# A change to a kernel

A Trainium2 kernel in raw Bass. Each change is traced through the code before it is run; then its result is given, and at the end why.

## The inputs

From the reference program:

~~~python
D_MODEL = 1024
BATCH = 1
SEQ = 256
DEPTH = 2
GRID_W = 64
CTX_LEN = 256
N_EVEN = (DEPTH + 1) // 2
N_ODD = DEPTH // 2
N_MOD = 6
A_HEAD_DIM = 64
A_WIDTH = D_MODEL // 2
A_HEADS = A_WIDTH // A_HEAD_DIM
DECAY_RANK = 64
ICLR_RANK = 64
GATE_RANK = 128
DECAY_SCALE = math.exp(-0.5)
GN_EPS = 64e-5
A_PROJ = 3 * A_WIDTH + 2 * DECAY_RANK + 2 * ICLR_RANK + GATE_RANK
A_SPLITS = (A_WIDTH, 2 * A_WIDTH, 3 * A_WIDTH,
            3 * A_WIDTH + DECAY_RANK, 3 * A_WIDTH + 2 * DECAY_RANK,
            3 * A_WIDTH + 2 * DECAY_RANK + ICLR_RANK, 3 * A_WIDTH + 2 * DECAY_RANK + 2 * ICLR_RANK)
B_WIDTH = D_MODEL // 2
B_BLOCK_DIM = 64
B_BLOCKS = B_WIDTH // B_BLOCK_DIM
CONV_W = 4
LRU_C = 8.0
EVEN_PROJ = A_PROJ + 2 * B_WIDTH
EVEN_MIX = A_WIDTH + B_WIDTH
C_QK_DIM = 64
C_V_DIM = 2 * C_QK_DIM
C_HEADS = D_MODEL // C_V_DIM
C_WIDTH = C_HEADS * C_V_DIM
Q_BLOCK = 128
ROPE_BASE = 10000.0
N_KEYS = 128
N_EXPERTS = N_KEYS * N_KEYS
PEER_HEADS = 8
PEER_QDIM = 256
~~~

The reference program's inputs, by name, type and shape:

~~~text
x: float32 [1, 256, 1024]
c: float32 [1, 1024]
ctx: float32 [1, 256, 1024]
c_ctx: float32 [1024]
w_mod: float32 [2, 1024, 6144]
b_mod: float32 [2, 6144]
even_w_in: float32 [1, 1024, 2944]
even_mu: float32 [1, 1920]
even_w_out: float32 [1, 1024, 1024]
rwkv_w0: float32 [1, 2, 512]
rwkv_w_up: float32 [1, 2, 64, 512]
rwkv_a0: float32 [1, 2, 512]
rwkv_a_up: float32 [1, 2, 64, 512]
rwkv_g_up: float32 [1, 128, 512]
rwkv_k_k: float32 [1, 512]
rwkv_k_a: float32 [1, 512]
rwkv_r_k: float32 [1, 8, 64]
rwkv_ln_w: float32 [1, 512]
rwkv_ln_b: float32 [1, 512]
lru_conv_w: float32 [1, 4, 512]
lru_conv_b: float32 [1, 512]
lru_wa: float32 [1, 2, 8, 64, 64]
lru_ba: float32 [1, 2, 512]
lru_wx: float32 [1, 2, 8, 64, 64]
lru_bx: float32 [1, 2, 512]
lru_lam: float32 [1, 2, 512]
attn_w_qkv: float32 [1, 1024, 3072]
attn_q_g: float32 [1, 64]
attn_k_g: float32 [1, 64]
attn_lam_q1: float32 [1, 64]
attn_lam_k1: float32 [1, 64]
attn_lam_q2: float32 [1, 64]
attn_lam_k2: float32 [1, 64]
attn_sub_g: float32 [1, 128]
attn_w_o: float32 [1, 1024, 1024]
peer_w_q: float32 [2, 1024, 2048]
peer_keys: float32 [2, 2, 128, 128]
peer_u: float32 [2, 16384, 1024]
peer_v: float32 [2, 16384, 1024]
~~~

## The kernel

This version passes the check below. Parts that the changes do not touch are left out, as marked.

~~~python
import math
from contextlib import ExitStack
import numpy as np
import concourse.bass as bass
from concourse import mybir
F32 = mybir.dt.float32
U32 = mybir.dt.uint32
ALU = mybir.AluOpType
ACT = mybir.ActivationFunctionType
AX = mybir.AxisListType.X
P = 128
D = 1024
KD = D // P
# ... lines 14 to 17 left out
HD = 64
# ... lines 19 to 23 left out
MOD_CHUNKS = 6 * D // 512
FIRST_CHUNKS = 2 * D // 512
GROUPS = 4
# ... lines 27 to 37 left out
TOPK = 16
NKEYS = 128
LAM_INIT = 0.8 - 0.6 * math.exp(-0.3)
SHIFT1, SCALE1, GATE1, SHIFT2, SCALE2, GATE2 = range(6)
ROPE_BASE = 10000.0
class Chain:
    def __init__(self, eng, sem):
        self.eng, self.sem, self.n = eng, sem, 0
    def __call__(self, ins):
        ins.then_inc(self.sem, 1)
        self.n = self.n + 1
        self.eng.wait_ge(self.sem, self.n)
# ... lines 50 to 56 left out
    def sb(self, name, shape, dt=F32):
        return self.stack.enter_context(self.nc.sbuf_tensor(f"{name}_{Phase.made}", shape, dt))
    def sems(self, *names):
        new = [self.nc.alloc_semaphore(f"{n}_{Phase.made}") for n in names]
        self.handles += new
        return new
# ... lines 63 to 76 left out
    seen = np.stack([np.concatenate([t < j, t <= j], 1), np.concatenate([t > j, t >= j], 1)], 1)
# ... lines 78 to 101 left out
def modulation(nc, a, ident, X, scol, sel, z, zT, wring, spare, modcol, load_next):
    HALVES, RING = 2 * FIRST_CHUNKS, MOD_RING
    TURN = 4
# ... lines 105 to 110 left out
        scolz = spare[:, 2, 0:32 * KD].rearrange("p (k c) -> p k c", k=KD)
        ss = ph.sb("ss", [P, TILES])
        ps = ph.ps
        c_in, sel_in, b_in, scol_zero, scol_done, tanh_done, half_done, silu_done, part_mm, acc_done, sums_mm, row_done, col_mm, col_done = ph.sems(
            "c_in", "sel_in", "b_in", "scol_zero", "scol_done", "tanh_done", "half_done", "silu_done", "part_mm", "acc_done", "sums_mm", "row_done", "col_mm", "col_done")
# ... lines 116 to 122 left out
            def _(sp):
                sp.dma_start(cin[:], a["cvec"]).then_inc(c_in, 16)
                for t in range(TILES):
                    sp.dma_start(X[:, t], a["x_tok"][t]).then_inc(x_in[t], 16)
                sp.dma_start(sel[:], a["c_sel"]).then_inc(sel_in, 16)
                sp.dma_start(ident[:], a["c_ident"]).then_inc(ident_in, 16)
                for i in range(HALVES):
                    if i >= RING:
                        sp.wait_ge(part_mm, i - RING + 1)
                    k0 = GROUPS * (i % 2)
                    sp.dma_start(wring[:, i % RING], a["w_mod"][0, i // 2, :, k0:k0 + GROUPS]).then_inc(w_in[i % RING], 16)
                    if i == RING - 1:
                        for seg in range(2):
                            sp.dma_start(brow[seg:seg + 1], a["b_mod"][:, 0, 0:2 * D]).then_inc(b_in, 16)
                load_next(sp)
# ... lines 138 to 249 left out
def groups(nc, bank, scol, weight, ks):
    for i, k in enumerate(ks):
        g = 32 * (k % GROUPS)
        m = nc.tensor.matmul(bank[g:g + 32], scol[:, k], weight[:, i], start=(k < GROUPS), stop=(k >= KD - GROUPS))
    return m
LRU_CHUNKS = [(0, c) for c in range(FIRST_CHUNKS, MOD_CHUNKS)]
LATE_CHUNKS = MOD_CHUNKS - FIRST_CHUNKS
def keep_busy(nc, bank, ident, rhs, count):
    for _ in range(count):
# ... lines 259 to 262 left out
def plus_one(n):
    return 1.0 if n // 2 in (SCALE1, SCALE2) else 0.0
def row_of(mod, layer, seg, part):
    return mod[layer, seg, part * D:(part + 1) * D].partition_broadcast(P)
def project_and_recur(nc, a, ident, zT, paR, rkv, kk, low, xb, gateF, wmod, wmod_in, wring, w_in, gw, gcol, gate_in,
                      yT, mod, scol, sel, rows, row_out):
    RING, PADS, BANKS, SEGW, SLOTS, HALF_RING = IN_RING, 3, 3, SEG + 4, len(row_out), 2
# ... lines 270 to 287 left out
        scolz = ph.sb("scolz", [P, KD, 32])
# ... lines 289 to 293 left out
        ps = ph.ps
        turn_mm, turned, ss_done, std_done = ph.sems("turn_mm", "turned", "ss_done", "std_done")
        c_in, mm_done, evac_done, pad_used, own, zero_done = ph.sems(
            "c_in", "mm_done", "evac_done", "pad_used", "prj_dve", "zero_done")
        scol_zero, scol_ready, part_mm, acc_done, sums_mm, row_done = ph.sems(
            "scol_zero", "scol_ready", "part_mm", "acc_done", "sums_mm", "row_done")
# ... lines 300 to 305 left out
            def _(sp):
                sp.dma_start(cw[:], a["conv"]).then_inc(c_in, 16)
                sp.dma_start(mu[:, 0], a["mu"]).then_inc(c_in, 16)
                sp.dma_start(k_k[:], a["rows"][:, 0]).then_inc(c_in, 16)
                sp.dma_start(gcol[:], a["gate_c"]).then_inc(gc_in, 16)
                for i in range(RING, IN_CHUNKS):
                    sp.wait_ge(mm_done, i - RING + 1)
                    sp.dma_start(wring[:, i % RING], a["w_in"][IN_ORDER[i]]).then_inc(w_in[i % RING], 16)
                    if i == RING:
                        sp.dma_start(gw[:], a["gate_w"]).then_inc(gw_in, 16)
# ... lines 316 to 538 left out
def rwkv_scan(nc, a, ident, low, rkv, kk, O, KT, rows_out):
    UNITS = [(0, 0), (1, 1), (0, 1), (1, 0), (0, 2), (1, 3), (0, 3), (1, 2)]
    NU = len(UNITS)
    seen_tile = {}
    for n, (_, t) in enumerate(UNITS):
        seen_tile.setdefault(t, n)
    with Phase(nc) as ph:
        tri = ph.sb("tri", [P, 2, P])
        ends_w = ph.sb("ends_w", [P, 2, 2])
        seen = ph.sb("seen", [P, 2, 2 * P])
        level = ph.sb("level", [P, 2, LEVELS - 1, HD], U32)
        eyes = ph.sb("eyes", [P, HD])
# ... lines 551 to 568 left out
        T = ph.sb("T", [P, HEADS, HD])
        TT = ph.sb("TT", [P, HEADS, HD])
        TTf = ph.sb("TTf", [P, 2, HEADS, P])
        X = ph.sb("X", [P, HEADS, HD])
# ... lines 573 to 577 left out
        S = ph.sb("S", [P, 2, PAIRS, HD])
        S0 = ph.sb("S0", [P, PAIRS, HD])
        ps = ph.ps
# ... lines 581 to 605 left out
        with nc.Block() as block:
            @block.sync
            def _(sp):
                sp.dma_start(up[:], a["up"]).then_inc(up_in, 16)
                for dst, src in ((tri[:], a["c_tri"]), (k_a[:], a["rows"][:, 1]), (ends_w[:], a["c_ends"]), (seen[:], a["c_seen"]),
                                 (level[:], a["c_level"])):
                    sp.dma_start(dst, src).then_inc(c_in, 16)
                for done in rows_out:
                    sp.wait_ge(done, 16 * (len(LRU_CHUNKS) // len(rows_out)))
# ... lines 615 to 646 left out
                def scores(n, side, banks, ready, pair):
                    for h in (2 * pair, 2 * pair + 1):
                        i = 2 * (h // 4) + h % 2
                        m = nc.tensor.matmul(ps[:, banks[i], place(h):place(h) + 256], side[half(h), n % 2, pair], qrF[half(h), n % 2, pair],
                                             start=True, stop=True)
                        if pair % 2:
                            m.then_inc(ready, 1)
# ... lines 654 to 895 left out
            def _(dve):
# ... lines 897 to 931 left out
                for n, (d, t) in enumerate(UNITS):
# ... lines 933 to 948 left out
                    def turn_off_blocks(g):
                        dve.wait_ge(y_done, 2 * (LEVELS * n + LEVELS - 2) + g + 1)
                        for lo in (0, HD):
                            at = lambda x: slice(lo + x.start, lo + x.stop)
                            r, c = (slice(HD // 2, HD), slice(0, HD // 2))[::1 - 2 * d]
                            ins = nc.vector.transpose(TT[at(c), 4 * g:4 * g + 4, r], T[at(r), 4 * g:4 * g + 4, c])
# ... lines 955 to 1013 left out
def rwkv_finish(nc, a, ident, low, rkv, O, KT, yT, modcol, scol, sel):
    with Phase(nc) as ph:
# ... lines 1016 to 1026 left out
        scolz = ph.sb("scolz", [P, KD, 32])
# ... lines 1028 to 1030 left out
        scol_zero, scol_ready, o_read, part_mm, acc_done, rsum_mm, rsum_done, row_done, b_in, col_mm, col_done, row_own = ph.sems(
            "scol_zero", "scol_ready", "o_read", "part_mm", "acc_done", "rsum_mm", "rsum_done", "row_done", "b_in", "col_mm", "col_done", "row_own")
        ps = ph.ps
        shift_in, sq_done, sum_done, gt_done = ph.sems("shift_in", "sq_done", "sum_done", "gt_done")
        c_in, th_done, sg_done, o_mm, g_mm, var_done, std_done, rk_done, bonus_done, tr_mm, ev_done, own, pool_own = ph.sems(
# ... lines 1036 to 1041 left out
        with nc.Block() as block:
            @block.sync
            def _(sp):
                sp.dma_start(rows[:], a["rows"][:, 2:4]).then_inc(c_in, 16)
                sp.dma_start(g_up[:], a["g_up"]).then_inc(c_in, 16)
                for i in range(HALVES):
                    k0 = GROUPS * (i % 2)
                    sp.dma_start(wmod[:, i], a["w_mod"][1, i // 2, :, k0:k0 + GROUPS]).then_inc(wmod_in[i], 16)
                sp.dma_start(shift[:], a["rows"][0, 4].rearrange("(c p) -> p c", p=P), allow_slow_non_contiguous=True).then_inc(shift_in, 16)
                for seg in range(2):
                    sp.dma_start(brow[seg:seg + 1], a["b_mod"][:, 1, 0:2 * D]).then_inc(b_in, 16)
            @block.scalar
            def _(act):
                nc.scalar.activation(sg[:], low[:, GD], ACT.Tanh, scale=0.5).then_inc(th_done, 1)
                act.wait_ge(o_read, 1)
                nc.scalar.activation(sq[:], O[:], ACT.Square).then_inc(sq_done, 1)
                for c in range(4):
                    act.wait_ge(g_mm, c + 1)
                    nc.scalar.activation(gT[:, c], ps[:, c], ACT.Copy).then_inc(gt_done, 1)
                act.wait_ge(var_done, 1)
                nc.scalar.activation(st[:], st[:], ACT.Sqrt).then_inc(std_done, 1)
                for n in range(FIRST_CHUNKS):
                    act.wait_ge(part_mm, 2 * n + 2)
                    if n >= 2:
                        act.wait_ge(rsum_mm, n - 1)
                    nc.scalar.activation(acc[:, n % 2], ps[:, 4 + n % 2], ACT.Copy).then_inc(acc_done, 1)
                    act.wait_ge(rsum_mm, n + 1)
                    nc.scalar.activation(row_[:, n], ps[0:2, 6 + n % 2], ACT.Copy).then_inc(rsum_done, 1)
            @block.gpsimd
            def _(pool):
                step = Chain(pool, pool_own)
                pool.wait_ge(c_in, 32)
                step(nc.gpsimd.tensor_tensor(KT[:], KT[:], rkv[:, 0], ALU.mult))
                nc.gpsimd.tensor_tensor(KT[:], KT[:], row(0), ALU.mult).then_inc(rk_done, 1)
                pool.wait_ge(b_in, 32)
                rstep = Chain(pool, row_own)
                for n in range(FIRST_CHUNKS):
                    if plus_one(n):
                        rstep(nc.gpsimd.tensor_scalar(brow[:, n], brow[:, n], plus_one(n), None, ALU.add))
                for n in range(FIRST_CHUNKS):
                    pool.wait_ge(rsum_done, n + 1)
                    nc.gpsimd.tensor_tensor(row_[:, n], row_[:, n], brow[:, n], ALU.add).then_inc(row_done, 1)
            @block.vector
            def _(dve):
# ... lines 1086 to 1120 left out
            def _(pe):
# ... lines 1122 to 1149 left out
def out_and_experts(nc, a, layer, ident, tiles, weight, yT, X, mod, home, ahead=None, after=None):
    RING, DIAGS, AHEAD = 8, 4, 2
# ... lines 1152 to 1159 left out
    NU = len(tiles) * HEADS
# ... lines 1161 to 1164 left out
    HALF = P // 2
# ... lines 1166 to 1169 left out
    with Phase(nc) as ph:
        h, scores, ring, w_q, bc, hcur, gate, sums, qT = home
# ... lines 1172 to 1175 left out
        diag = ph.sb("diag", [P, DIAGS, HALF])
        eyes = ph.sb("eyes", [P, HALF])
# ... lines 1178 to 1184 left out
        at = ph.sb("at", [P, 2, TOPK], U32)
# ... lines 1186 to 1195 left out
        weights = ph.sb("weights", [P, NU + 1, TOPK])
# ... lines 1197 to 1202 stand in the diff
        k_in, wf_in, wq0_in, wq1_in, g2_in = ph.sems("k_in", "wf_in", "wq0_in", "wq1_in", "g2_in")
        g1_in, bc_in = ph.sems("g1_first", "g1_second"), ph.sems("bc_first", "bc_second")
        wq_in = (wq0_in, wq1_in)
        w_in = ahead[1] if ahead else ph.sems(*[f"wout_in{k}" for k in range(KD)])
        proj_mm, ps_read, x_done, ss_done, mean_done, std_done, h_done, tr_mm, ev_done, table_done, out_own = ph.sems(
            "proj_mm", "ps_read", "x_done", "ss_done", "mean_done", "std_done", "h_done", "tr_mm", "ev_done", "table_done", "out_own")
        (c_in, routed, max_done, exp_done, dot_done, gelu_done, diag_done, mm_done, out_done, h_ready, added, route_own, unit_own,
         tile_own, pad_done) = ph.sems(
            "c_in", "routed", "max_done", "exp_done", "dot_done", "gelu_done", "diag_done", "mm_done", "out_done", "h_ready", "added",
            "route_own", "unit_own", "tile_own", "pad_done")
        row_in = ph.sems(*[f"row_in{i}" for i in range(RING)])
        eyes_done, = ph.sems("eyes_done")
# ... lines 1215 to 1217 left out
        with nc.Block() as block:
            @block.sync
            def _(sp):
# ... lines 1221 to 1245 left out
            def _(pool):
                for n in range(NU):
                    pool.wait_ge(routed, n + 1)
                    for j in range(TOPK):
                        s = n * TOPK + j
                        if s == RING - 1:
                            pool.wait_ge(q_mm, 2 * AHEAD)
                        if s >= RING:
                            pool.wait_ge(mm_done, DIAGS + s - RING + 1)
                        nc.gpsimd.indirect_dma_start(
                            ring[:, s % RING], None, uv, bass.IndirectOffsetOnAxis(ap=experts[:, n, j:j + 1], axis=0)
                        ).then_inc(row_in[s % RING], 16)
                if after:
                    nxt.gpsimd(pool)
            @block.scalar
            def _(act):
# ... lines 1262 to 1264 left out
                def copy_query(slot, m, t0):
# ... lines 1266 to 1268 left out
                    nc.scalar.activation(qT[:, m, t0 * P:N], q_bank(m)[:, t0 * P:N], ACT.Copy).then_inc(q_done, 1)
                def copy_scores(slot, m, t0):
                    act.wait_ge(s_mm, slot * 2 + m + 1)
                    head = slot - HEADS if t0 else slot
                    if tiles == list(range(tiles[0], tiles[0] + NT)):
                        nc.scalar.activation(by_head[:, t0:NT, bass.ds(head, 1), m],
                                             s_bank(m)[:, t0 * P:N].rearrange("p (t h n) -> p t h n", t=NT - t0, h=1),
                                             ACT.Copy).then_inc(s_done, 1)
                        return
                    for i, n in [run for run in runs if run[0] >= t0]:
# ... lines 1279 to 1284 stand in the diff
                            nxt.scalar_row(act, (n - LAST) * TOPK + j)
                        if j == EXP_AT and n_routes(n):
                            act.wait_ge(max_done, n + 2)
                            nc.scalar.activation(ex[:], best[:], ACT.Exp, bias=nmax[:], accum_out=total[:]).then_inc(exp_done, 1)
# ... lines 1289 to 1295 stand in the diff
                    return after is not None and isinstance(n, int) and n >= LAST
                def n_routes(n):
                    return not (n_is_last(n) and n == NU - 1)
                def next_h(i):
                    nc.scalar.activation(hcur[:].unsqueeze(1), h[:, bass.ds(i, 1)], ACT.Copy).then_inc(h_ready, 1)
                def tile_end(i):
                    act.wait_ge(dot_done, (i + 1) * (HEADS * TOPK))
                    next_h(i + 1)
                    act.wait_ge(mm_done, (i + 1) * (HEADS * TOPK) + DIAGS)
                    if not (isinstance(i, int) and i == 0):
                        act.wait_ge(added, i)
                    nc.scalar.activation(sums[upper, 0:512], ps[upper, 0], ACT.Copy)
                    nc.scalar.activation(sums[upper, 512:D], ps[lower, 0], ACT.Copy)
# ... lines 1309 to 1334 left out
                nc.scalar.activation(ex[:], best[:], ACT.Exp, bias=nmax[:], accum_out=total[:]).then_inc(exp_done, 1)
                turned(1)
                for j in range(TOPK):
                    if NT > 2 and j == FIRST_QUERY:
                        root(2)
                    if j == EXP_AT:
# ... lines 1341 to 1345 left out
                        nc.scalar.activation(ex[:], best[:], ACT.Exp, bias=nmax[:], accum_out=total[:]).then_inc(exp_done, 1)
# ... lines 1347 to 1353 stand in the diff
                    unit(n, n + AHEAD)
# ... lines 1355 to 1371 left out
            def _(pe):
# ... lines 1373 to 1480 left out
            def _(dve):
# ... lines 1482 to 1485 left out
                def route_part(step, n, part, scored=None):
# ... lines 1487 to 1513 left out
                    if part == 6:
                        step(tt(hot[:], hl[:].unsqueeze(3).broadcast_to([P, 2, TOPK, TOPK]),
                                iota[:].unsqueeze(1).unsqueeze(1).broadcast_to([P, 2, TOPK, TOPK]), ALU.is_equal))
                        step(tt(hot[:], hot[:], at[:].unsqueeze(2).broadcast_to([P, 2, TOPK, TOPK]), ALU.mult))
                        step(nc.vector.tensor_reduce(sel[:], hot[:], AX, ALU.add))
# ... lines 1519 to 1521 left out
                    if part == 9:
# ... lines 1523 to 1533 stand in the diff
                ostep = Chain(dve, out_own)
                tt(eyes[:], ident[:, upper], ident[:, lower], ALU.add).then_inc(eyes_done, 1)
# ... lines 1536 to 1556 left out
                dve.wait_ge(c_in, 16)
                dve.wait_ge(table_done, 1)
                dve.sem_clear(route_own)
                first = Chain(dve, route_own)
# ... lines 1561 to 1563 left out
                norm(1)
                route_part(first, 0, 9)
# ... lines 1566 to 1573 stand in the diff
                            out(2 if j == FIRST_QUERY else 3)
                            norm(2 if j == FIRST_QUERY else 3)
                        dve.wait_ge(row_in[j % RING], (n * (TOPK // RING) + j // RING + 1) * 16)
# ... lines 1577 to 1593 stand in the diff
                    if i == 0:
                        dve.wait_ge(g2_in, 16 * len(SEGS))
                    if i == NT - 1:
                        g = gate[:, seg_of(i)]
                        dve.wait_ge(added, i)
                        dve.wait_ge(mm_done, NU * TOPK + DIAGS)
# ... lines 1600 to 1622 left out
class NextProjection:
    CHUNKS = (2, 3, 0, 1, 4, 5)
    LAST_CHUNKS = (5, 2, 3, 4)
# ... lines 1626 to 1632 stand in the diff
        self.tiles, self.ring, self.diags, self.row_in = tiles, ring, diags, row_in
        self.mm_done, self.added, self.h_ready, self.q_mm, self.s_done = mm_done, added, h_ready, q_mm, s_done
# ... lines 1635 to 1639 left out
        self.w = [h_w[:, 2 * D * i:2 * D * (i + 1)].rearrange("p (k n) -> p k n", k=GROUPS) for i in range(self.W_SLOTS)]
        self.w_ring = [ring[:, i].rearrange("p (k n) -> p k n", k=GROUPS) for i in range(8)]
# ... lines 1642 to 1645 left out
        self.scolz = keys[:].rearrange("p m n -> p (m n)").rearrange("p (k c) -> p k c", k=KD)
# ... lines 1647 to 1658 left out
        self.tail_in = ph.sems(*[f"w_tail_in{i}" for i in range(5)])
        self.late_in = ph.sems(*[f"w_late_in{i}" for i in range(len(self.LATE_SLOTS))])
        self.groups = []
# ... lines 1662 to 1695 left out
    def sync(self, sp):
# ... lines 1697 to 1701 left out
        for n in range(2 * len(self.CHUNKS)):
# ... lines 1703 to 1708 left out
            k0 = GROUPS * (n % 2)
            sp.dma_start(self.w[n % self.W_SLOTS], a["w_qkv"][self.CHUNKS[n // 2], :, k0:k0 + GROUPS]).then_inc(self.w_in[n % self.W_SLOTS], 16)
        rows = TILES * HEADS * TOPK
# ... lines 1712 to 1719 stand in the diff
        return by_pe[i], sum(1 for x in by_pe if x == by_pe[i])
    def late_slot(self, chunk, half):
        i = self.LATE_ORDER.index((chunk, half))
        return i, self.w_ring[self.LATE_SLOTS[i % len(self.LATE_SLOTS)]], i % len(self.LATE_SLOTS), 16 * (i // len(self.LATE_SLOTS) + 1)
# ... lines 1724 to 1729 stand in the diff
                by_pe, count = self.late_before(i - len(self.LATE_SLOTS))
                pool.wait_ge(self.late_mm if by_pe else self.late_done, count)
            _, slot, s, _ = self.late_slot(chunk, half)
            pool.dma_start(slot, self.a["w_mod"][1, FIRST_CHUNKS + chunk, :, GROUPS * half:GROUPS * half + GROUPS]).then_inc(self.late_in[s], 16)
# ... lines 1734 to 1743 left out
    def multiply(self, pe, m):
# ... lines 1745 to 1759 left out
        ins = self.nc.tensor.matmul(self.bank(g), self.zT[:, self.groups[g][2], 4 * half + k], self.w[h % self.W_SLOTS][:, k],
# ... lines 1761 to 1777 left out
    def late_groups(self, pe, chunk, bank):
        for half in range(2):
            _, w, s, landed = self.late_slot(chunk, half)
            pe.wait_ge(self.late_in[s], landed)
            groups(self.nc, self.ps[:, bank], self.scolz, w, range(GROUPS * half, GROUPS * half + GROUPS)).then_inc(self.late_mm, 1)
    def tensor_end(self, pe):
# ... lines 1784 to 1787 left out
        pe.wait_ge(self.head_done, len(self.heads_of))
# ... lines 1789 to 1800 stand in the diff
                    w = self.w[{(5, 0): 1, (5, 1): 2, (4, 1): 0}[c, half]]
                else:
                    at = {(2, 0): 0, (2, 1): 1, (3, 0): 2, (3, 1): 3, (4, 0): 4}[c, half]
                    w = self.w_ring[at]
                    if k % 4 == 0:
# ... lines 1806 to 1817 stand in the diff
        out = self.nat.rearrange("p b n -> p (b n)") if i == 1 else self.z
# ... lines 1819 to 1822 left out
    def make_z(self, act, i, n):
# ... lines 1824 to 1826 left out
        self.nc.scalar.activation(self.z, self.X[:, self.tiles[i]], ACT.Identity, scale=self.ss[:, i:i + 1]).then_inc(self.z_done, 1)
    def scaled_z(self, act, i, ks, banks):
        t = self.tiles[i]
        for k in ks:
            ins = self.nc.scalar.activation(self.zT[:, t, k], self.ps[:, banks[k // 4], (k % 4) * P:(k % 4) * P + P], ACT.Identity,
                                            scale=self.modcol[:, 1, 1, k, t // 2:t // 2 + 1], bias=self.modcol[:, 1, 0, k, t // 2:t // 2 + 1])
# ... lines 1833 to 1841 left out
    def scale_heads(self, act, q, n, bank, part):
# ... lines 1843 to 1846 left out
        for e in part:
            ins = self.nc.scalar.activation(self.nat[:, q % 2, e * HD:(e + 1) * HD], bank[:, e * HD:(e + 1) * HD], ACT.Identity, scale=self.ssq[:, q, e:e + 1])
# ... lines 1849 to 1856 left out
    def scalar_row(self, act, r):
# ... lines 1858 to 1889 left out
        if r in self.copy_at:
            g = self.copy_at[r]
            self.keep_values(act, g, self.bank(g), self.groups[g][1], self.groups[g][2])
# ... lines 1893 to 1896 left out
    def late_copy(self, act, chunk, bank):
        act.wait_ge(self.late_mm, 2 * chunk + 2)
        self.nc.scalar.activation(self.mod_acc[:, chunk], self.ps[:, bank], ACT.Copy).then_inc(self.late_ev, 1)
    def scalar_end(self, act):
# ... lines 1901 to 1903 left out
        self.root_z(act, slice(3, 4), 2)
# ... lines 1905 to 1911 stand in the diff
                self.keep_values(act, g, b, c, last)
            else:
                q = q0 + c - 2
# ... lines 1915 to 1925 stand in the diff
    def invert_z(self, dve, which, n):
# ... lines 1927 to 1929 left out
        tt = self.nc.vector.tensor_tensor
# ... lines 1931 to 1952 left out
        tt, group = self.nc.vector.tensor_tensor, lambda x: x.rearrange("p (g d) -> p g d", d=HD)
# ... lines 1954 to 1972 left out
    def vector_row(self, dve, r):
# ... lines 1974 to 1993 left out
        for part in range(2):
            if r - 2 - part in self.scale_at:
                g = self.scale_at[r - 2 - part]
                _, c, t, _ = self.groups[g]
# ... lines 1998 to 2001 left out
    def add_half(self, dve, chunk, half):
        i, w, s, landed = self.late_slot(chunk, half)
        dve.wait_ge(self.late_in[s], landed)
        step = 3 * (self.late_before(i)[1] - 1)
        acc = self.mod_acc[:, chunk]
        for n in range(GROUPS):
            c = self.scol[:, GROUPS * half + n, 1:2]
            if half == 0 and n == 0:
                ins = self.nc.vector.tensor_scalar(acc, w[:, n], c, None, ALU.mult)
            else:
                ins = self.nc.vector.scalar_tensor_tensor(acc, w[:, n], c, acc, ALU.mult, ALU.add)
            if n < GROUPS - 1:
                ins.then_inc(self.late_own, 1)
                dve.wait_ge(self.late_own, step + n + 1)
        ins.then_inc(self.late_done, 1)
        dve.wait_ge(self.late_done, self.late_before(i)[1])
    def vector_end(self, dve):
        last, q0 = self.tiles[-1], len(self.heads_of)
        by_dve = [x for x in self.LATE_ORDER if x[0] >= self.PE_LATE]
# ... lines 2021 to 2034 stand in the diff
            q = q0 + n
# ... lines 2036 to 2039 left out
        for x in by_dve[at:]:
            self.add_half(dve, *x)
def attention(nc, a, ident, qT, kT, v, oT, mod, mod_acc, scol, gate2_out, w_o, w_o_in, space):
    NU = 2 * HEADS
    SCALE = HD ** -0.5
    DEEP, TURN, OUT = 3, 6, 7
    PART = 2 * D
    with Phase(nc) as ph:
        lams = ph.sb("lams", [P, 4, HD])
        sub_g = ph.sb("sub_g", [P, P])
        lp = ph.sb("lp", [P, 2, HD])
        ls = ph.sb("ls", [P, 2])
        nlam = ph.sb("nlam", [P, 1])
# ... lines 2053 to 2056 left out
        late_b = space[:, 3 * PART:3 * PART + D].rearrange("p (j n) -> p j n", n=512)
        late_row = space[:, 3 * PART + D:4 * PART].rearrange("p (j n) -> p j n", n=512)
# ... lines 2059 to 2064 left out
        scolz = ph.sb("scolz", [P, KD, 32])
        w_late = [space[:, 4 * PART + PART * i:4 * PART + PART * (i + 1)].rearrange("p (k n) -> p k n", k=GROUPS) for i in range(4)]
# ... lines 2067 to 2073 stand in the diff
            "c_in", "ls_done", "lam_exp", "s_mm", "max_done", "exp_done", "a_done", "at_mm", "at_done",
            "pv_mm", "sq_done", "o_done", "var_done", "std_done", "on_done", "ot_mm", "ot_done", "att_dve")
        pair = lambda u: slice(2 * (u % DEEP), 2 * (u % DEEP) + 2)
        with nc.Block() as block:
            @block.sync
            def _(sp):
                sp.dma_start(lams[:], a["lams"]).then_inc(c_in, 16)
                for g in range(GROUPS):
                    sp.dma_start(late_b[32 * g:32 * g + 32], rows_at(a["b_mod"][0, 1])[g].partition_broadcast(32)).then_inc(lb_in, 16)
                sp.dma_start(sub_g[:], a["sub_g"]).then_inc(sub_in, 16)
                for i in range(4):
                    sp.dma_start(w_late[i], a["w_mod"][1, MOD_CHUNKS - 2 + i // 2, :, GROUPS * (i % 2):GROUPS * (i % 2) + GROUPS]).then_inc(w_late_in[i], 16)
# ... lines 2086 to 2096 left out
            def _(pe):
                def scores(u):
                    h, t = u // 2, u % 2
                    if u >= DEEP:
                        pe.wait_ge(exp_done, 2 * (u - DEEP + 1))
                    for m in range(2):
                        rows = slice(HD * m, HD * m + HD)
                        i = nc.tensor.matmul(ps[:, 2 * (u % DEEP) + m], qT[rows, h, t * P:(t + 1) * P], kT[rows, h], start=True, stop=True)
                    i.then_inc(s_mm, 1)
                def values(u):
# ... lines 2107 to 2110 left out
                    for k in range(TILES):
                        m = nc.tensor.matmul(ps[:, OUT, 0:P], aT[:, u % 2, k], v[:, k, h * P:(h + 1) * P],
                                             start=(k == 0), stop=(k == TILES - 1))
                    m.then_inc(pv_mm, 1)
                def late(bank, chunks):
                    for c in chunks:
                        g = c % GROUPS
                        m = nc.tensor.matmul(ps[32 * g:32 * g + 32, bank], ones[:], mod_acc[:, c], start=True, stop=True)
                    m.then_inc(late_mm, 1)
# ... lines 2120 to 2156 stand in the diff
                    if u >= 2:
                        act.wait_ge(a_done, u - 1)
                    act.wait_ge(max_done, u + 1)
                    for m in range(2):
                        nc.scalar.activation(E[:, u % 2, m], ps[:, 2 * (u % DEEP) + m], ACT.Exp, scale=SCALE,
                                             bias=nmax[:, u % 2, m:m + 1], accum_out=tot[:, u % 2, m:m + 1]).then_inc(exp_done, 1)
                def squares(u):
# ... lines 2164 to 2166 left out
                    nc.scalar.activation(sq[:, u % 2], ps[:, OUT, 0:P], ACT.Square, scale=inv[:, u % 2, 0:1], accum_out=ss[:, u % 2, u // 2:u // 2 + 1]).then_inc(sq_done, 1)
                softmax(0)
                act.wait_ge(ls_done, 1)
                nc.scalar.activation(ls[:], ls[:], ACT.Exp).then_inc(lam_exp, 1)
                for u in range(NU):
                    if u + 1 < NU:
# ... lines 2173 to 2182 stand in the diff
                    nc.scalar.activation(aT[:, u % 2].rearrange("p k t -> p (k t)"), ps[:, TURN], ACT.Copy).then_inc(at_done, 1)
# ... lines 2184 to 2194 stand in the diff
                tt = nc.vector.tensor_tensor
                nc.vector.memset(ones[:], 1.0).then_inc(ones_done, 1)
                nc.vector.memset(scolz[:], 0.0).then_inc(scol_zero, 1)
                def maxima(u):
                    nm = nmax[:, u % 2]
                    dve.wait_ge(s_mm, u + 1)
                    step(nc.vector.tensor_reduce(nm, ps[:, pair(u)], AX, ALU.max))
                    nc.vector.tensor_scalar(nm, nm, -SCALE, None, ALU.mult).then_inc(max_done, 1)
# ... lines 2203 to 2225 stand in the diff
                    if u >= 2:
# ... lines 2227 to 2229 left out
                    step(nc.vector.reciprocal(inv[:, b], tot[:, b]))
# ... lines 2231 to 2237 stand in the diff
                    if u + 2 < NU:
# ... lines 2239 to 2245 left out
                step(nc.vector.tensor_scalar(ss[:], ss[:], 1.0 - LAM_INIT, None, ALU.mult))
                dve.wait_ge(o_done, NU)
# ... lines 2248 to 2254 stand in the diff
        def sb(stack, name, shape):
            return stack.enter_context(nc.sbuf_tensor(name, shape, F32))
        ident = sb(ctx, "ident", [P, P])
        X = sb(ctx, "X", [P, TILES, D])
# ... lines 2259 to 2263 left out
        with ExitStack() as layer:
# ... lines 2265 to 2307 left out
            mod_acc = gate_acc[:].rearrange("p (c n) -> p c n", n=512)
# ... lines 2309 to 2323 left out
def store(nc, X, out):
    with Phase(nc) as ph:
        stored, = ph.sems("stored")
        with nc.Block() as block:
            @block.sync
            def _(sp):
                for t in range(2):
                    sp.dma_start(out[0, t * P:(t + 1) * P], X[:, 2 + t]).then_inc(stored, 16)
                sp.wait_ge(stored, 32)
def arrays(v):
# ... lines 2334 to 2339 left out
    for g, w in enumerate((v["lru_wa"][0], v["lru_wx"][0])):
        for b in range(8):
            at = (b % 2) * HD
# ... lines 2343 to 2374 left out
def kernel(**inputs):
# ... lines 2376 to 2378 left out
    ins = arrays({k: np.asarray(x) for k, x in inputs.items()})
# ... lines 2380 to 2384 left out
~~~

## The check

Each version is built for the chip and then run in the instruction-level simulator with its race detector on. The run must end, and the outputs must be finite and agree with the reference within bounds. A version can fail by a data race, a semaphore race, a deadlock, NaN or inf, wrong values, a read of memory that it has not written, or a refusal by the build. The simulator fills memory that was never written with NaN and refuses most reads of bytes that still belong to an earlier tile. The race detector takes semaphore waits and drains, with what follows from them, as order. Queue order serves between TensorE's matmuls and transposes, except in the row-tile case below; on another engine it does not order a compute instruction's write after an earlier compute instruction's read, whatever the distance. It also counts as data races, when nothing orders them, two engines on one PSUM bank and 32-partition quadrant, reads included; two matmuls from different row tiles of one tiling mode into one bank and quadrant; and two Pool instructions in which different Q7 cores both read or both write the same 16 partitions, the cores being counted from each operand's start partition. A wait on an engine's compute instruction covers its earlier compute instructions. Most reads of SBUF or PSUM bytes last written under another tensor's name are refused, padding included.

## Change 1, to the kernel above

~~~diff
--- before.py
+++ after.py
@@ -1197,6 +1197,8 @@
         wcur = ph.sb("wcur", [P, TOPK])
         dots = ph.sb("dots", [P, TOPK])
         gel = ph.sb("gel", [P, TOPK])
+        coef = ph.sb("coef", [P, TOPK])
+        coef_done, = ph.sems("coef_done")
         q_bank, s_bank = lambda m: ph.ps[:, 2 + m, 0:N], lambda m: ph.ps[:, 4 + m, 0:N]
         ps = ph.ps
         q_mm, q_done, s_mm, s_done = ph.sems("q_mm", "q_done", "s_mm", "s_done")
@@ -1279,6 +1281,15 @@
                         ins = nc.scalar.activation(by_head[:, i:i + n, bass.ds(head, 1), m],
                                                    s_bank(m)[:, P * tiles[i]:P * (tiles[i] + n)].rearrange("p (t h n) -> p t h n", t=n, h=1), ACT.Copy)
                     ins.then_inc(s_done, 1)
+                def make_diag(n, j):
+                    nc.scalar.activation(gel[:, j:j + 1], dots[:, j:j + 1], ACT.Gelu_apprx_tanh).then_inc(gelu_done, 1)
+                    if j == 0:
+                        act.wait_ge(unit_own, n + 1)
+                    act.wait_ge(gelu_done, n * TOPK + j + 1)
+                    nc.scalar.activation(coef[:, j:j + 1], gel[:, j:j + 1], ACT.Identity, scale=wcur[:, j:j + 1]).then_inc(coef_done, 1)
+                    act.wait_ge(mm_done, n * TOPK + j + 1)
+                    act.wait_ge(coef_done, n * TOPK + j + 1)
+                    nc.scalar.activation(diag[:, j % DIAGS], eyes[:], ACT.Identity, scale=coef[:, j:j + 1]).then_inc(diag_done, 1)
                 def unit(n, slot, t0=0):
                     for j in range(TOPK):
                         if n_is_last(n):
@@ -1289,7 +1300,7 @@
                         if slot is not None and j in Q_COPY_AT:
                             copy_query(slot, Q_COPY_AT.index(j), t0)
                         act.wait_ge(dot_done, n * TOPK + j + 1)
-                        nc.scalar.activation(gel[:, j:j + 1], dots[:, j:j + 1], ACT.Gelu_apprx_tanh).then_inc(gelu_done, 1)
+                        make_diag(n, j)
                         if slot is not None and j in S_COPY_AT:
                             copy_scores(slot, S_COPY_AT.index(j), t0)
                 def n_is_last(n):
@@ -1347,7 +1358,7 @@
                     if j in FIRST_SCORE:
                         copy_query(AHEAD, FIRST_SCORE.index(j), 0)
                     act.wait_ge(dot_done, j + 1)
-                    nc.scalar.activation(gel[:, j:j + 1], dots[:, j:j + 1], ACT.Gelu_apprx_tanh).then_inc(gelu_done, 1)
+                    make_diag(0, j)
                     if j in FIRST_S_COPY:
                         copy_scores(AHEAD, FIRST_S_COPY.index(j), 0)
                 with act.Fori(1, HEADS - AHEAD) as n:
@@ -1523,11 +1534,6 @@
                         dve.wait_ge(exp_done, n + 1)
                         step(nc.vector.reciprocal(total[:], total[:]))
                         step(nc.vector.tensor_scalar(weights[:, bass.ds(n, 1)], ex[:].unsqueeze(1), total[:], None, ALU.mult))
-                def make_diag(n, j, step):
-                    dve.wait_ge(gelu_done, n * TOPK + j + 1)
-                    dve.wait_ge(mm_done, n * TOPK + j + 1)
-                    nc.vector.tensor_scalar(diag[:, j % DIAGS], eyes[:], gel[:, j:j + 1], wcur[:, j:j + 1],
-                                            ALU.mult, ALU.mult).then_inc(diag_done, 1)
                 nc.vector.memset(scores[:, NU], 0.0).then_inc(pad_done, 1)
                 dve.wait_ge(pad_done, 1)
                 dve.sem_clear(out_own)
@@ -1566,8 +1572,9 @@
                 def unit(i, n, scored=None):
                     dve.sem_clear(route_own)
                     step = Chain(dve, route_own)
+                    if not (isinstance(n, int) and n == 0):
+                        dve.wait_ge(diag_done, n * TOPK)
                     nc.vector.tensor_copy(wcur[:].unsqueeze(1), weights[:, bass.ds(n, 1)]).then_inc(unit_own, 1)
-                    dve.wait_ge(unit_own, n + 1)
                     dve.wait_ge(h_ready, i + 1)
                     for j in range(TOPK):
                         if NT > 2 and isinstance(n, int) and n == 0 and j in (FIRST_QUERY, EXP_AT):
@@ -1577,17 +1584,12 @@
                         u = ring[:, j % RING, 0:D]
                         nc.vector.tensor_tensor_reduce(u, u, hcur[:], 1.0, 0.0, ALU.mult, ALU.add,
                                                        dots[:, j:j + 1]).then_inc(dot_done, 1)
-                        if j >= 2:
-                            make_diag(n, j - 2, step)
                         if not (isinstance(n, int) and after and n == NU - 1):
                             route_part(step, n + 1, j, scored)
                         if isinstance(n, int) and after and n >= LAST:
                             if n == LAST and j == ADD_AT:
                                 add(i - 1)
                             nxt.vector_row(dve, (n - LAST) * TOPK + j)
-                    make_diag(n, TOPK - 2, step)
-                    make_diag(n, TOPK - 1, step)
-                    dve.wait_ge(diag_done, n * TOPK + TOPK)
                 def add(i):
                     dve.sem_clear(tile_own)
                     tstep = Chain(dve, tile_own)
@@ -1626,7 +1628,7 @@
     Z_AT, MM_AT, MM_END = 9, 16, 124
     W_SLOTS, LATE_SLOTS = 3, (5, 6, 7)
     PE_LATE = 2
-    LATE_ORDER = ((0, 0), (0, 1), (2, 0), (2, 1), (3, 0), (1, 0), (3, 1), (1, 1), (4, 0), (4, 1), (5, 0), (5, 1))
+    LATE_ORDER = ((2, 0), (2, 1), (3, 0), (3, 1), (4, 0), (4, 1), (5, 0), (5, 1), (0, 0), (0, 1), (1, 0), (1, 1))
     def __init__(self, nc, a, ident, ph, yT, X, h_w, qT, kT, v, modcol, scol, mod_acc, tiles, mm_done, added, h_ready, q_mm, s_done, keys, ring, diags, row_in):
         self.nc, self.a, self.ident, self.ps, self.X = nc, a, ident, ph.ps, X
         self.qT, self.kT, self.v, self.modcol, self.scol, self.mod_acc = qT, kT, v, modcol, scol, mod_acc
@@ -1712,8 +1714,6 @@
         sp.wait_ge(self.row_in[-1], 16 * (rows // len(self.row_in)))
         for i, (c, half) in enumerate(((2, 0), (2, 1), (3, 0), (3, 1), (4, 0))):
             sp.wait_ge(self.mm_done, self.diags + rows - 8 + i + 1)
-            if i == 2:
-                sp.wait_ge(self.late_in[1], 16)
             sp.dma_start(self.w_ring[i], a["w_qkv"][c, :, GROUPS * half:GROUPS * half + GROUPS]).then_inc(self.tail_in[i], 16)
     def late_before(self, i):
         by_pe = [x[0] < self.PE_LATE for x in self.LATE_ORDER[:i + 1]]
@@ -1724,6 +1724,8 @@
     def gpsimd(self, pool):
         rows = TILES * HEADS * TOPK
         for i, (chunk, half) in enumerate(self.LATE_ORDER):
+            if i == 0:
+                pool.wait_ge(self.tail_in[2], 16)
             if i < len(self.LATE_SLOTS):
                 pool.wait_ge(self.mm_done, self.diags + rows - 8 + self.LATE_SLOTS[i] + 1)
             else:
@@ -1789,12 +1791,9 @@
         pe.wait_ge(self.v_done, 6)
         keep_busy(self.nc, self.ps[:, 5], self.ident[:], self.X[:, 0, 0:512], 4)
         self.turn_z(pe, 3, (2, 3))
-        self.late_groups(pe, 0, 4)
         pe.wait_ge(self.z_ev, 4)
         pe.wait_ge(self.z_ev2, 1)
         for i, (g, c, bank) in enumerate(self.tail):
-            if c == 5:
-                pe.wait_ge(self.late_ev, 1)
             for k in range(KD):
                 half = k // 4
                 if c == 5 or (c == 4 and half == 1):
@@ -1806,12 +1805,12 @@
                         pe.wait_ge(self.tail_in[at], 16)
                 ins = self.nc.tensor.matmul(self.ps[:, bank], self.zT[:, last, k], w[:, k % 4], start=(k == 0), stop=(k == KD - 1))
             ins.then_inc(self.group_mm, 1)
-            if c == 5:
-                self.late_groups(pe, 1, 2)
             if c == 3:
+                self.late_groups(pe, 0, 2)
                 self.turn_heads(pe, len(self.heads_of), self.ps[:, self.tail[1][2]])
             if c == 4:
                 self.turn_heads(pe, len(self.heads_of) + 1, self.ps[:, self.tail[2][2]])
+        self.late_groups(pe, 1, 3)
     def square_z(self, act, i):
         if i >= 2:
             act.wait_ge(self.z_sq, i)
@@ -1905,7 +1904,6 @@
         self.make_z(act, 3, 2)
         act.wait_ge(self.z_mm, 4)
         self.scaled_z(act, 3, range(4), (2, 3)).then_inc(self.z_ev, 1)
-        self.late_copy(act, 0, 4)
         for i, (g, c, bank) in enumerate(self.tail):
             b = self.ps[:, bank]
             if c >= 4:
@@ -1915,11 +1913,11 @@
                 self.square_heads(act, g, q, b)
                 self.root_heads(act, slice(q, q + 1), 5 + c - 2)
                 self.scale_heads(act, q, 5 + c - 2, b, range(HEADS))
-            if c == 5:
-                self.late_copy(act, 1, 2)
             if c == 3:
                 self.keep_heads(act, q0, self.ps[:, self.tail[1][2]], 2, last)
+                self.late_copy(act, 0, 2)
         self.keep_heads(act, q0 + 1, self.ps[:, self.tail[2][2]], 3, last)
+        self.late_copy(act, 1, 3)
     def mean_z(self, dve, which, n):
         dve.wait_ge(self.z_sq, n)
         self.nc.vector.tensor_scalar(self.ss[:, which], self.ss[:, which], 1.0 / D, RMS_EPS, ALU.mult, ALU.add).then_inc(self.z_mean, 1)
@@ -2021,14 +2019,13 @@
         dve.wait_ge(self.added, 4)
         self.mean_z(dve, slice(3, 4), 4)
         self.invert_z(dve, slice(3, 4), 2)
-        self.add_half(dve, *by_dve[0])
         dve.wait_ge(self.z_mm, 4)
         for k in range(4, KD):
             ins = self.nc.vector.tensor_scalar(self.zT[:, last, k], self.ps[:, 3, (k - 4) * P:(k - 3) * P], self.modcol[:, 1, 1, k, last // 2:last // 2 + 1],
                                                self.modcol[:, 1, 0, k, last // 2:last // 2 + 1], ALU.mult, ALU.add)
         ins.then_inc(self.z_ev2, 1)
-        at = 1
-        for n, count in enumerate((3, 2)):
+        at = 0
+        for n, count in enumerate((5, 2)):
             for x in by_dve[at:at + count]:
                 self.add_half(dve, *x)
             at += count
@@ -2067,7 +2064,7 @@
         w_late_in = ph.sems(*[f"w_late_in{i}" for i in range(4)])
         sub_in, scol_zero, scol_ready, part_mm, part_done = ph.sems("sub_g_in", "scol_zero", "scol_ready", "part_mm", "part_done")
         rows_at = lambda x: x[2 * D:6 * D].rearrange("(j g n) -> g j n", g=GROUPS, n=512)
-        one_done, = ph.sems("one_done")
+        one_done, lp_done, nlam_done, pool_own = ph.sems("one_done", "lp_done", "nlam_done", "att_pool")
         ps = ph.ps
         ones_done, late_mm, late_done, lb_in, late_out = ph.sems("ones_done", "late_mm", "late_done", "lb_in", "late_out")
         c_in, ls_done, lam_exp, s_mm, max_done, exp_done, a_done, at_mm, at_done, pv_mm, sq_done, o_done, var_done, std_done, on_done, ot_mm, ot_done, own = ph.sems(
@@ -2120,37 +2117,35 @@
                 scores(0)
                 scores(1)
                 pe.wait_ge(ones_done, 1)
-                late(4, range(4))
-                late(5, range(4, 6))
+                late(TURN, range(4, 6))
+                late(OUT, range(4))
                 for u in range(NU):
-                    if u >= 1 and u + 2 < NU:
+                    if u + 2 < NU:
                         scores(u + 2)
+                    if u == 0:
+                        pe.wait_ge(late_done, 1)
+                    if u == 1:
+                        pe.wait_ge(late_done, 2)
                     if u >= 1:
                         values(u - 1)
-                    if u == NU - 2:
-                        pe.wait_ge(exp_done, 2 * (NU - 2))
-                        pe.wait_ge(scol_ready, 1)
-                        for i in range(4):
-                            pe.wait_ge(w_late_in[i], 16)
-                            groups(nc, ps[:, 2 * ((NU - 3) % DEEP) + i // 2], scolz, w_late[i],
-                                   range(GROUPS * (i % 2), GROUPS * (i % 2) + GROUPS)).then_inc(part_mm, 1)
                     pe.wait_ge(a_done, u + 1)
                     if u >= 1:
                         pe.wait_ge(at_done, u)
                     for k in range(TILES):
                         m = nc.tensor.transpose(ps[:, TURN, k * P:(k + 1) * P], A[:, u % 2, k * P:(k + 1) * P], ident[:])
                     m.then_inc(at_mm, 1)
-                    if u == 0:
-                        pe.wait_ge(late_done, 2)
-                        scores(2)
                 values(NU - 1)
-                pe.wait_ge(part_done, 2)
-                late(5, range(6, 8))
+                pe.wait_ge(scol_ready, 1)
+                for i in range(4):
+                    pe.wait_ge(w_late_in[i], 16)
+                    groups(nc, ps[:, 4 + i // 2], scolz, w_late[i], range(GROUPS * (i % 2), GROUPS * (i % 2) + GROUPS)).then_inc(part_mm, 1)
                 for g in range(4):
                     pe.wait_ge(on_done, g // 2 + 1)
                     for c in range(4):
                         m = nc.tensor.transpose(ps[:, g, c * P:(c + 1) * P], o[:, g // 2, 4 * (g % 2) + c], ident[:])
                     m.then_inc(ot_mm, 1)
+                pe.wait_ge(part_done, 2)
+                late(OUT, range(6, 8))
             @block.scalar
             def _(act):
                 def softmax(u):
@@ -2173,10 +2168,6 @@
                         softmax(u + 1)
                     if u >= 1:
                         squares(u - 1)
-                    if u == NU - 1:
-                        for c in range(2):
-                            act.wait_ge(part_mm, 2 * c + 2)
-                            nc.scalar.activation(mod_acc[:, 6 + c], ps[:, 2 * ((NU - 3) % DEEP) + c], ACT.Copy).then_inc(part_done, 1)
                     act.wait_ge(at_mm, u + 1)
                     if u >= 2:
                         act.wait_ge(pv_mm, u - 1)
@@ -2184,11 +2175,32 @@
                 squares(NU - 1)
                 act.wait_ge(var_done, 1)
                 nc.scalar.activation(ss[:], ss[:], ACT.Sqrt).then_inc(std_done, 1)
+                for c in range(2):
+                    act.wait_ge(part_mm, 2 * c + 2)
+                    nc.scalar.activation(mod_acc[:, 6 + c], ps[:, 4 + c], ACT.Copy).then_inc(part_done, 1)
                 for g in range(4):
                     act.wait_ge(ot_mm, g + 1)
                     half = 4 * (g % 2)
                     nc.scalar.activation(oT[:, half:half + 4, (g // 2) * P:(g // 2 + 1) * P],
                                          ps[:, g].rearrange("p (c t) -> p c t", c=4), ACT.Copy).then_inc(ot_done, 1)
+            @block.gpsimd
+            def _(pool):
+                pstep = Chain(pool, pool_own)
+                pool.wait_ge(c_in, 16)
+                nc.gpsimd.tensor_tensor(lp[:], lams[:, 0:4:2], lams[:, 1:4:2], ALU.mult).then_inc(lp_done, 1)
+                pool.wait_ge(lb_in, 16 * GROUPS)
+                raised = [FIRST_CHUNKS + g for g in range(LATE_CHUNKS) if plus_one(FIRST_CHUNKS + g)]
+                for c in raised:
+                    g = c - FIRST_CHUNKS
+                    b = late_b[32 * (g % GROUPS):32 * (g % GROUPS) + 32, g // GROUPS]
+                    ins = nc.gpsimd.tensor_scalar(b, b, plus_one(c), None, ALU.add)
+                    if c == raised[-1]:
+                        ins.then_inc(one_done, 1)
+                    else:
+                        pstep(ins)
+                pool.wait_ge(lam_exp, 1)
+                pstep(nc.gpsimd.tensor_tensor(nlam[:], ls[:, 1:2], ls[:, 0:1], ALU.subtract))
+                nc.gpsimd.tensor_scalar(nlam[:], nlam[:], -LAM_INIT, None, ALU.add).then_inc(nlam_done, 1)
             @block.vector
             def _(dve):
                 step = Chain(dve, own)
@@ -2203,23 +2215,14 @@
                 def copy_out(u):
                     dve.wait_ge(sq_done, u + 1)
                     nc.vector.scalar_tensor_tensor(o[:, u % 2, u // 2], ps[:, OUT, 0:P], inv[:, u % 2, 0:1], sub_g[:], ALU.mult, ALU.mult).then_inc(o_done, 1)
-                def late_rows():
-                    dve.wait_ge(lb_in, 16 * GROUPS)
-                    for g in range(LATE_CHUNKS):
-                        if plus_one(FIRST_CHUNKS + g):
-                            b = late_b[32 * (g % GROUPS):32 * (g % GROUPS) + 32, g // GROUPS]
-                            step(nc.vector.tensor_scalar(b, b, plus_one(FIRST_CHUNKS + g), None, ALU.add))
-                    dve.wait_ge(late_mm, 2)
-                    tt(late_row[:, 0], ps[:, 4], late_b[:, 0], ALU.add).then_inc(late_done, 1)
-                    tt(late_row[0:HD, 1], ps[0:HD, 5], late_b[0:HD, 1], ALU.add).then_inc(late_done, 1)
                 maxima(0)
+                dve.wait_ge(lp_done, 1)
+                nc.vector.tensor_reduce(ls[:], lp[:], AX, ALU.add).then_inc(ls_done, 1)
                 maxima(1)
-                dve.wait_ge(c_in, 16)
-                step(tt(lp[:], lams[:, 0:4:2], lams[:, 1:4:2], ALU.mult))
-                nc.vector.tensor_reduce(ls[:], lp[:], AX, ALU.add).then_inc(ls_done, 1)
-                dve.wait_ge(lam_exp, 1)
-                step(tt(nlam[:], ls[:, 1:2], ls[:, 0:1], ALU.subtract))
-                step(nc.vector.tensor_scalar(nlam[:], nlam[:], -LAM_INIT, None, ALU.add))
+                dve.wait_ge(one_done, 1)
+                dve.wait_ge(late_mm, 1)
+                tt(late_row[0:HD, 1], ps[0:HD, TURN], late_b[0:HD, 1], ALU.add).then_inc(late_done, 1)
+                dve.wait_ge(nlam_done, 1)
                 for u in range(NU):
                     b = u % 2
                     dve.wait_ge(exp_done, 2 * u + 2)
@@ -2231,7 +2234,8 @@
                     step(nc.vector.tensor_scalar(inv[:, b, 1:2], inv[:, b, 1:2], tot[:, b, 0:1], nlam[:], ALU.mult, ALU.mult))
                     nc.vector.scalar_tensor_tensor(A[:, b], E[:, b, 1], inv[:, b, 1:2], E[:, b, 0], ALU.mult, ALU.add).then_inc(a_done, 1)
                     if u == 0:
-                        late_rows()
+                        dve.wait_ge(late_mm, 2)
+                        tt(late_row[:, 0], ps[:, OUT], late_b[:, 0], ALU.add).then_inc(late_done, 1)
                         dve.wait_ge(scol_zero, 1)
                         nc.vector.tensor_copy(scolz[:, :, 0:1], scol[:, :, 1:2]).then_inc(scol_ready, 1)
                         dve.wait_ge(sub_in, 16)
@@ -2248,7 +2252,7 @@
                 for t in range(2):
                     tt(o[:, t], o[:, t], ss[:, t].unsqueeze(2).broadcast_to([P, HEADS, P]), ALU.mult).then_inc(on_done, 1)
                 dve.wait_ge(late_mm, 3)
-                tt(late_row[HD:P, 1], ps[HD:P, 5], late_b[HD:P, 1], ALU.add).then_inc(late_done, 1)
+                tt(late_row[HD:P, 1], ps[HD:P, OUT], late_b[HD:P, 1], ALU.add).then_inc(late_done, 1)
 def build(nc, a, out):
     mod = nc.dram_tensor("modulation_rows", [2, 2, 6 * D], F32, kind="Internal").ap()
     with ExitStack() as ctx:
~~~

### Trace

1. Hunks in order.
- a. New SBUF tile `coef` [P, TOPK] and semaphore `coef_done`.
- b. `make_diag` moves to ScalarE: Gelu into `gel`, `coef = gel*wcur`, `diag = eyes*coef`; waits on `unit_own`, `gelu_done`, `mm_done`, `coef_done`.
- c. Both ScalarE row loops call `make_diag`.
- d. VectorE `make_diag` is removed, with its waits on `gelu_done` and `mm_done`.
- e. VectorE `unit`: waits `diag_done >= n*TOPK` before the `wcur` copy; loses `unit_own >= n+1`, the `make_diag` calls and the closing `diag_done` wait.
- f. `LATE_ORDER`: VectorE chunks 2 to 5 first, TensorE chunks 0 and 1 last.
- g. Sync drops the `late_in[1]` wait; GpSimd gains `tail_in[2] >= 16`.
- h. `tensor_end`: late groups move to bank 2 (at c == 3) and bank 3 (end); the `late_ev` wait goes.
- i. `scalar_end`: `late_copy` follows with banks 2 and 3.
- j. `vector_end`: half counts become (5, 2), starting at 0.
- k. Attention: new semaphores, `late` into TURN (6) and OUT (7), `groups` into banks 4 and 5 at the end, a new GpSimd block, VectorE reordered.

2. Write of `eyes` against the new ScalarE read. The writer is `tt(eyes[:], ...).then_inc(eyes_done, 1)` on VectorE. ScalarE `make_diag` runs after `act.wait_ge(dot_done, j + 1)`. The dot is a later VectorE instruction, and a wait on an engine's compute instruction covers its earlier compute instructions. The read is ordered.

3. `wcur`. The copy increments `unit_own` to n+1, and ScalarE waits for it at j == 0. The copy for n+1 waits `diag_done >= (n+1)*16`, which covers all 16 `coef` reads of unit n. Under a register n the isinstance test is false and the wait is issued, with n >= 1. Both directions hold.

4. `dots`, `gel`, `coef` reuse. The dot (n+1, j) overwrites `dots[:, j]` after the same `diag_done` wait, which covers the Gelu reads of unit n. Gelu (n+1, j) overwrites `gel[:, j]` after `coef_done` for (n, j) was waited on ScalarE. The write of `coef` (n+1, j) follows `dot_done` (n+1, j), which follows VectorE's `diag_done` wait. `diag[:, j % 4]` keeps the old `mm_done >= s+1` wait. For s = 0 it needs 1; the `DIAGS` offset in the pool wait `DIAGS + s - RING + 1` implies 4 early increments, whose lines are left out.

5. Does ScalarE's new `mm_done` wait close a cycle? Diag s needs the matmul of row s-4, which needs diag s-4 and whatever TensorE runs before it. TensorE's loop (1373 to 1480) is left out. Printed ScalarE order: `copy_query` sits before row j's diag and `copy_scores` after. VectorE previously issued diag j-2 after dot j; ScalarE now issues diag j after dot j, which is earlier relative to the copies. At Exp: `max_done >= n+2` at j == EXP_AT comes from `route_part(n+1, ·)`, which needs only VectorE progress and scores. VectorE no longer blocks on `mm_done` inside a unit, though it blocks on `row_in`, which needs `mm_done` of row s-8. That needs diag s-8, issued on ScalarE before the Exp wait whenever the max part lies fewer than 8 rows past EXP_AT. Part 9 waits for the exp at j = 9, with row 9 needing diag 1. No printed cycle.

6. Removed closing wait `diag_done >= n*16+16`. It preceded `dve.sem_clear(route_own)` of the next unit. The clear concerns VectorE's own chain, whose `step` waits for each increment. Previously the wait also covered every earlier VectorE instruction; now the clear rests on the chain waits. Parts 6 and 9 use `step` throughout; the other parts are left out. At the phase end `add` for the last tile waits `mm_done >= NU*TOPK + DIAGS`, covering the last diag.

7. Late ring. Index i uses slot (5, 6, 7)[i % 3]. Halves i = 0..7 belong to VectorE and i = 8..11 to TensorE. For i = 8, 9, 10 GpSimd waits `late_done` 6, 7, 8; for i = 11 it waits `late_mm >= 1`. `late_groups(pe, 0, 2)` at c == 3 needs halves 8 and 9, so `late_done >= 7`. VectorE does 5 halves, head work for q0 (n = 0), then 2 more, reaching 7 before head work for q0+1. Head work q0 needs the c == 2 group, already issued (order 5, 2, 3, 4). `turn_heads` for q0 comes after `late_groups`; whether VectorE's n = 0 work waits on it is in lines left out (2036 to 2039). Half 10 needs the eighth add, in the closing loop. The `tail_in[2]` wait is met from `mm_done` alone. No cycle among printed lines.

8. Banks 2 and 3 in `tensor_end`. Bank 2 was read by `scaled_z` and bank 3 by VectorE; TensorE waits `z_ev >= 4` and `z_ev2 >= 1` first. The tail banks are left out; the old code put late chunk 1 in bank 2 and chunk 0 in bank 4 with a guard before c == 5, which suggests c == 5 uses bank 4. Whether bank 3 is a tail bank cannot be read; if so, chunk 1's write at the end would need a wait on `keep_values`.

9. Attention banks. `late(TURN, 4..5)` writes quadrants 0 and 1 of bank 6, giving `late_mm` 1; `late(OUT, 0..3)` gives 2. The transposes into TURN at u = 0 wait `late_done >= 1`, met by the VectorE add before its loop. `values(0)` into OUT waits `late_done >= 2`, issued at u == 0 after `a_done`. `scores(2)` writes banks 4 and 5, unused before. Both increments come from VectorE in order.

10. End of attention. NU = 16, so unit 14 uses banks 4 and 5 (14 % 3 = 2). `groups` there follows `a_done >= 16`, behind `exp_done >= 32`, covering both readers. `late(OUT, 6..7)` writes partitions 64 to 127 of bank 7; `on_done` follows `dve.wait_ge(o_done, NU)`, and `copy_out` waited `sq_done`. ScalarE copies the parts after `std_done` and TensorE issues `groups` before the `on_done` wait, so no cycle.

11. GpSimd block. `lp` and `nlam` are SBUF operands, legal there. `raised` holds n in 4..11 with n//2 in (1, 4): 8 and 9, so g = 4, 5, slices `late_b[0:32, 1]` and `[32:64, 1]`. The first is chained, the second increments `one_done`. The two tensor-tensor ops start at partition 0 for all operands. `lp` op and the first `late_b` op have no wait on the `lp` op between them but touch different tiles with the same core mapping. `nlam` subtract starts after the second `late_b` op with no wait: that op reads and writes partitions 32 to 63 counted as cores 0 and 1, while the subtract reaches those partitions with cores 2 and 3. The only wait is `lam_exp >= 1`, which follows `ls_done`, issued on VectorE before `dve.wait_ge(one_done, 1)`. Nothing orders the pair, and the check counts different cores both reading or writing the same 16 partitions as a race. The bytes differ (`late_b` against `nlam`, `ls`); the rule as stated names partitions only.

12. Weighing. Steps 2 to 10 close or rest on unseen lines, with a deadlock in step 7 and bank 3 in step 8 possible. Step 11 is a printed unordered pair that meets the stated Pool rule on every schedule, unless the rule also needs shared bytes. The forecast is a data race.

Verdict before the run: it fails with a data race (chance of passing: 35 in 100).

### Result

The version failed with a data race.

~~~text
RaceCondition: Serialization hazard (Pool instruction with Q7 core 0 reading SBUF partitions 32-47 then Pool instruction with Q7 core 2 reading SBUF partitions 32-47): the earlier instruction is Pool instruction #689 and engine Pool is only synchronized with Pool instructions through #688 when the current instruction issues; two Q7 cores both reading, or both writing, the same 16 SBUF partitions at the same time can corrupt data and hang the Pool engine (seen on trn2 hardware). Make the Pool engine wait for the earlier instruction's completion before it issues the current one.
Earlier instruction:
I-16010 :  PL TensorScalarPtr wait:S[att_pool_6]>=1 out=[dt.float32@ring_set+530944:[[16384, 32], [1, 512]]] in=[dt.float32@ring_set+530944:[[16384, 32], [1, 512]], 1] op0=AluOpType.add reverse0=False op1=AluOpType.bypass reverse1=False apply_transpose=False is_tensor_scalar_addr=False is_scalar_tensor_tensor=False is_tensor_tensor_scan=False negate_second_output=False  update:S[one_done_6]++1
Current instruction:
I-16012 :  PL TensorTensor wait:S[lam_exp_6]>=1 out=[dt.float32@nlam_6_set:[[1, 128], [1, 1]]] in=[dt.float32@ls_6_set+1:[[2, 128], [1, 1]], dt.float32@ls_6_set:[[2, 128], [1, 1]]] op=AluOpType.subtract  update:S[att_pool_6]++1
~~~

## Trying a fix

Step 11 found this. Instruction #689 is the second `late_b` add, whose Q7 core 0 reads partitions 32-47; the current instruction is the `nlam` subtract, whose core 2 reads them. Pool is synchronized only through #688, so it must wait for `one_done` first.

~~~diff
--- before.py
+++ after.py
@@ -2199,4 +2199,5 @@
                     else:
                         pstep(ins)
+                pool.wait_ge(one_done, 1)
                 pool.wait_ge(lam_exp, 1)
                 pstep(nc.gpsimd.tensor_tensor(nlam[:], ls[:, 1:2], ls[:, 0:1], ALU.subtract))
~~~

The new wait covers #689 and earlier Pool instructions before the subtract issues. It names an increment already issued on Pool, so it closes no cycle, and no count changes. The other Pool pairs in the block are chained or share their core mapping. The remaining risk is a hidden fault: the first two `late_done` increments now finish in swapped order, and the left-out output waits may depend on it. Chance of passing: 77 in 100.

The patched version passed the check.

The run confirms that `pool.wait_ge(one_done, 1)` removes the race and that no second fault shows; the patched version was not run on a chip. It is a cure: only the overlap of the last `late_b` add with the subtract goes. "it must wait for `one_done`" is too strong: `late_done` at 1 follows that add through VectorE, so a Pool wait on it would order the pair too.

## Why change 1 failed

The deciding rule comes from the check's description: two Pool instructions in which different Q7 cores both read, or both write, the same 16 partitions need an order. Before the change these operations ran on VectorE under `step`, with no Q7 cores involved. The Trainium skill (GPSIMD Engine Reference) agrees that consecutive Pool instructions are no barrier between cores. The message reports possible corruption and hangs on trn2.

The trace in hindsight. Step 11 decided it.

Step 7 is false in "met from `mm_done` alone": sync first passes `sp.wait_ge(self.row_in[-1], ...)`.

The message settles step 12's doubt: the rule needs no shared bytes, since `ring_set` differs from `nlam_6_set` and `ls_6_set`. The patched version keeps the lines behind the deadlock doubt of step 7 and the bank 3 doubt of step 8, so neither fails the check.

Steps 4 to 8 rested on left-out lines, and step 8's "suggests c == 5 uses bank 4" was a guess.

To carry over. When operations move to GpSimd, compare the start partitions of Pool instructions that nothing orders yet, reads against reads and writes against writes, even on unrelated tiles. Where different cores then reach the same 16 partitions, check that Pool itself drains or waits on the earlier one's semaphore, or on one that follows from it; an increment that only another engine waits on does not order them.
